# A change to a kernel

A Trainium2 kernel in raw Bass. Each change is traced through the code before it is run; then its result is given, and at the end why.

## The inputs

From the reference program:

~~~python
D_MODEL = 2048
BATCH = 1
SEQ = 256
DEPTH = 1
HEAD_DIM = 128
N_ATTN_HEADS = 8
ATTN_WIDTH = N_ATTN_HEADS * HEAD_DIM
N_CONV_GROUPS = 8
CONV_CH = N_CONV_GROUPS * HEAD_DIM
MIX_WIDTH = ATTN_WIDTH + CONV_CH
IN_COLS = 3 * ATTN_WIDTH + 2 * CONV_CH
CONV_K = 31
MOBA_BLOCK = 256
MOBA_TOPK = 3
Q_CHUNK = 128
D_FF = -(-8 * D_MODEL // (3 * 256)) * 256
N_MOD = 6
RMS_EPS = 1e-6
LN_EPS = 1e-5
NEG_INF = -1e30
CHUNK = 64
N_META = 16
D_ATTN = D_MODEL // 2
ATTN_HEADS = D_ATTN // HEAD_DIM
POOL_WINDOWS = (2, 4, 8, 16)
N_POOL_GROUPS = len(POOL_WINDOWS)
D_POOL = D_MODEL // 2
POOL_GROUP_DIM = D_POOL // N_POOL_GROUPS
D_FF_2 = 11 * D_MODEL // 4
CONV_WIDTH = 3
Q_BLOCK = 128
EPS = 1e-6
SPLIT_SIZES = (D_ATTN, D_ATTN, D_ATTN, ATTN_HEADS, D_POOL, D_MODEL, D_MODEL)
SPLIT_IDX = tuple(int(i) for i in np.cumsum(SPLIT_SIZES)[:-1])
D_IN = sum(SPLIT_SIZES)
F_OFF = 3 * D_ATTN
_drawn_inputs = setup_inputs
def setup_inputs(seed=0):
    out = dict(first_inputs(seed))
    for name, value in second_inputs(seed + 1).items():
        if name != "x":
            out[name + "_2"] = value
    return out
def setup_inputs(seed=0):
    import zlib
    import numpy as np
    out = dict(_drawn_inputs(seed))
    spreads = {}
    factors = {'mix_pre_g': 7.378,
     'mix_post_g': 7.185,
     'conv_b': 4.908,
     'conv_ln_g': 7.377,
     'conv_ln_b': 8.0,
     'ffn_pre_g': 5.957,
     'ffn_post_g': 7.903,
     'mix_pre_g_2': 3.217,
     'mix_post_g_2': 11.642,
     'ffn_pre_g_2': 9.057,
     'ffn_conv_b_2': 21.383,
     'ffn_post_g_2': 65.15}
    for name, (base, spread) in spreads.items():
        noise = np.random.default_rng([zlib.crc32(name.encode()), seed]).standard_normal(out[name].shape)
        drawn = base * np.exp(spread * noise) if base else spread * noise
        out[name] = __import__('jax').numpy.asarray(drawn.astype(out[name].dtype))
    for name, factor in factors.items():
        out[name] = (out[name] * factor).astype(out[name].dtype)
    return out
~~~

## The kernel

This version passes the check below. Parts that the changes do not touch are left out, as marked.

~~~python
import numpy as np
import concourse.bass as bass
from concourse import mybir
from contextlib import ExitStack, contextmanager
D = 2048
KT = D // 128
SEQ, META = 256, 16
ALL = SEQ + META
LIVE0 = META - 2
LIVE = ALL - LIVE0
HD, HEADS = 128, 8
DA = HD * HEADS
# ... lines 13 to 18 left out
MODS = 6
# ... lines 20 to 22 left out
LEAD = 3
# ... lines 24 to 26 left out
QSUM = sum(QW)
# ... lines 28 to 35 left out
TURN_ORDER = ["x", "x", "x"] + ["y", "y", "x"] + ["y", "x"] * 4 + ["y", "y"]
SUM_COLS = ((2, 128), (2, 128), (3, LIVE // 3), (2, 128))
# ... lines 38 to 63 stand in the diff
SB, ST = slice(META, ALL), slice(LIVE0, ALL)
SF = slice(META, ALL + 2)
ROW = 320
class Count:
    def __init__(self, start=0):
        self.c, self.i, self.per, self.c0 = start, None, 0, 0
    def enter(self, i, per):
        self.i, self.per, self.c0 = i, per, self.c
    def leave(self, trips):
        assert self.c - self.c0 == self.per, (self.c - self.c0, self.per)
        self.c, self.i = self.c0 + self.per * trips, None
    def at(self, mult=1, add=0):
        base = self.c * mult + add
        return base if self.i is None or not self.per else self.i * (self.per * mult) + base
    def div(self, d, mult, add):
        base = (self.c // d) * mult + add
        if self.i is None or not self.per:
            return base
        assert self.per % d == 0
        return self.i * (self.per // d * mult) + base
    def mod(self, d):
        assert self.i is None or self.per % d == 0
        return self.c % d
    def next(self, n=1, mult=1, add=0):
        self.c += n
        return self.at(mult, add)
# ... lines 90 to 114 left out
    for c, _ in counts:
# ... lines 116 to 118 left out
def build(nc, tokens, params, conv_taps, f_bias, ada_first, ada_w, w_in, w_out, w_gate, w_up, w_down, w_in_2, w_f_2,
# ... lines 120 to 123 left out
    with ctx:
# ... lines 125 to 132 left out
        def place(name, reg, off, shape, dt=f32):
            n = 4
            for s in shape[1:]:
                n *= s
            spans = {"hhi": ("hhi", "hlo")}.get(reg, (reg,))
            assert off + n <= sum(sizes[r] for r in spans), name
            return nc.alloc_sbuf_tensor_at(name, shape, dt, offset=base + region[reg] + off, align_bytes=4)
        def rows(name, reg, off, n, dt=f32r):
# ... lines 141 to 144 left out
        def sem(name):
            return ctx.enter_context(nc.semaphore(name))
# ... lines 147 to 149 left out
        xt = place("xt", "xt", 0, [128, KT, ALL])
# ... lines 151 to 169 left out
        sm1 = place("sm1", "r2", 22784, [128, 128 + SEQ])
        v_t1 = place("v_t1", "r2", 24832, [128, 2, 128])
        p_t1 = place("p_t1", "r2", 25856, [128, 384])
        sq_pair = [place(f"sq_pair{n}", reg, off, [128, 2, 2, SUM_W[n]])
                   for n, (reg, off) in enumerate((("r1", 0), ("r2", 27200), ("r3", 4352), ("r2", 29248)))]
        sq_sum = [place(f"sq_sum{n}", reg, off, [128, 2, SUM_W[n]])
                  for n, (reg, off) in enumerate((("r1", 4096), ("r2", 31296), ("r3", 0), ("r2", 33344)))]
# ... lines 177 to 183 stand in the diff
        hid_lo_b = place("hid_lo_b", "r3", 4288, [128, 4, SEQ], f32r)
        tg = place("tg", "r2", 20992, [128, 4, LIVE])
        tu = place("tu", "r2", 25120, [128, 4, LIVE])
        us = place("us", "r2", 20992, [128, 8, LIVE])
        sigg = place("sigg", "r2", 192, [128, 2, SEQ])
        tap_sum = place("tap_sum", "hlo", 16576, [128, 4, SEQ])
        tap_part = [place(f"tap_part{n}", "r2", off, [128, 4, SEQ]) for n, off in enumerate((33792, 27392))]
# ... lines 191 to 200 left out
        sm = place("sm", "r2", 23936, [128, QSUM])
# ... lines 202 to 217 left out
        pcol = sb("pcol", [128, 7, 128])
        cwt = sb("cwt", [128, AT, CONV_K])
        ident = sb("ident", [128, 128])
        ones = sb("ones", [128, 128])
# ... lines 222 to 228 left out
        mod = sb("mod", [128, MODS, KT])
        cact = sb("cact", [128, KT])
        coef = sb("coef", [128, 4, KT])
        bf = sb("bf", [HEADS, 1])
        mx = sb("mx", [128, 3])
        rs = sb("rs", [128, 3])
        col = sb("col", [128, 2, 3])
        bank = ctx.enter_context(nc.psum_tensor("bank", [128, 8, 512], f32))
        B_S, B_N, B_P, B_V = 4, 5, 6, 7
        adab, ccol, pscale = pcol[:, 0, 0:96], pcol[:, 0, 96:112], pcol[:, 0, 112:120]
        g_mix1, g_mixp1, g_ffn1, g_ffnp1 = (pcol[:, 1, 16 * n:16 * n + 16] for n in range(4))
# ... lines 240 to 250 left out
        c_loaded, rows_loaded = sem("c_loaded"), sem("rows_loaded")
        consts = sem("consts")
        cact_ready = sem("cact_ready")
        pre_loaded = [sem(f"pre_loaded{n}") for n in range(4)]
# ... lines 255 to 261 stand in the diff
        row_copied = sem("row_copied")
        pair_squared, pair_added = sem("pair_squared"), sem("pair_added")
        ada_sum, acc_summed = sem("ada_sum"), sem("acc_summed")
        mod_ready = sem("mod_ready")
        coef_ready, coef_first = sem("coef_ready"), sem("coef_first")
# ... lines 267 to 294 left out
        soft = sem("soft")
        p_masked = sem("p_masked")
        v_copied, p_exp = sem("v_copied"), sem("p_exp")
        p_ready = sem("p_ready")
# ... lines 299 to 326 left out
        def _(sp):
# ... lines 328 to 345 left out
            sp.dma_start(pcol[:, 0, :], params[:, 0, :]).then_inc(c_loaded, 16)
            def pre(i):
                if i >= 4:
                    sp.wait_ge(pre_used if KINDS[i - 4] == "S" else tile_used, NTH[i - 4] + 1)
                sp.dma_start(ada_pre[:, i % 4], ada_first[i]).then_inc(pre_loaded[i % 4], 16)
            def opened(q, g):
                half(block(w_in, q, (N_A if g % 2 else N_G) + g // 2))
            for i in range(7):
                pre(i)
            opened(0, 0)
            pre(7)
# ... lines 357 to 368 stand in the diff
                nums = [sp.snap(i + n) for n in (N_Q, N_K, N_V)]
# ... lines 370 to 430 left out
        def _(gp):
            gp.memset(ident[:, :], 0.0).then_inc(consts, 1)
            gp.memset(ones[:, :], 1.0).then_inc(consts, 1)
# ... lines 434 to 443 left out
            def ada_load(a):
                slot, (part, kt) = ADA_SLOT[a], ADA_ROW[a]
                before = [b for b in range(a) if ADA_SLOT[b] == slot]
                if before and before[-1] in SUMMED:
                    gp.wait_ge(row_added, SUMMED.index(before[-1]) + 1)
                elif before:
                    gp.wait_ge(ada_used, TIMED.index(before[-1]) + 1)
# ... lines 451 to 467 left out
            gp.memset(y[:, :, SB], 0.0).then_inc(y_zero, 1)
# ... lines 469 to 490 left out
            gp.memset(y[:, :, SB], 0.0).then_inc(y_zero, 1)
        @block.scalar
        def _(act):
            halves, done, banks = Count(), Count(RING), Banks()
            def convert():
                if halves.i is None and halves.c >= HALVES:
                    return
                slot = halves.mod(RING)
                act.wait_ge(raw_loaded[slot], halves.div(RING, 16, 16))
                act.wait_ge(half_used, halves.at(1, 1))
                act.activation(w_hi[:, slot], raw[:, slot], ACT.Copy).then_inc(hi_ready, 1)
                halves.next()
# ... lines 503 to 513 left out
            act.dma_start(xt[:, :, :].rearrange("p t n -> p (t n)"), tokens).then_inc(rows_loaded, 16)
            act.dma_start(pcol[:, 1:7, :], params[:, 1:7, :]).then_inc(rows_loaded, 16)
            act.dma_start(cwt[:, :, :], conv_taps).then_inc(rows_loaded, 16)
            act.dma_start(bf[:, :], f_bias).then_inc(rows_loaded, 16)
            def quarters(b, n):
                return bank[:, b, 0:512 if n == 4 else 256].rearrange("p (a b) -> p a b", a=n)
            act.wait_ge(c_loaded, 16)
# ... lines 521 to 527 stand in the diff
                act.activation(stat[:, 0:width], bank[:, B_N, 0:width], ACT.Sqrt, scale=1.0 / n,
                               bias=eps[:, 0:1] if n == D else eps[:, 1:2]).then_inc(root_ready, 1)
            def col_sqrt(step):
                n, w = SUM_COLS[step]
                act.wait_ge(sum_ready, step + 1)
                act.activation(col[0:w, 0, 0:n], bank[0:w, B_N, 0:n], ACT.Sqrt, scale=1.0 / D, bias=eps[0:w, 0:1])\
                   .then_inc(col_root, 1)
            def pair_square(step, j, src, added=None):
# ... lines 536 to 539 left out
                act.activation(sq_pair[step][:, j % 2], src, ACT.Square).then_inc(pair_squared, 1)
# ... lines 541 to 544 left out
            def next_h(step, squared, cols, gain):
# ... lines 546 to 558 left out
                act.activation(stat[:, 0:width], bank[:, B_N, 0:width], ACT.Copy).then_inc(quads_copied, 1)
                root(width, (quads_total, step + 1))
            def h_tile(kt, cols, shift=None):
                act.wait_ge(term_ready, terms.next())
                if shift is None:
                    act.activation(h1_hi[:, kt, :], y[:, kt, cols], ACT.Copy).then_inc(h_hi_ready, 1)
# ... lines 565 to 567 left out
            def copy_rows(n, b):
                act.activation(rows_sb[:, n % 2], bank[:, b, :], ACT.Copy).then_inc(row_copied, 1)
            def copy_first(q):
                act.wait_ge(pre_used, 4 * q + 4)
                act.activation(rows_pre[:, :], bank[:, B_V, :], ACT.Copy).then_inc(row_copied, 1)
            def h_tiles(q, ks):
                act.wait_ge(pre_mod, q + 1)
# ... lines 575 to 584 stand in the diff
            convert()
            h_tiles(0, (3,))
            for q in (1, 2):
# ... lines 588 to 590 left out
                for _ in range(2):
                    convert()
# ... lines 593 to 606 stand in the diff
                    act.wait_ge(ag_up, n)
                act.activation(sigg[:, :, :], both(b), ACT.Sigmoid).then_inc(ag_sig, 1)
# ... lines 609 to 615 left out
            def tap_unit(u):
                g, k = u // ACT_TAPS, u % ACT_TAPS
                j = DVE_TAPS + 1 + k
                if k == 0 and g:
                    act.wait_ge(taps_added, ACT_TAPS * g)
                if k > 2:
                    act.wait_ge(taps_added, u - 2)
                for t in range(4):
                    dst = tap_part[k % 2] if k else tap_sum
                    act.activation(dst[:, t, :], upad[:, 4 * g + t, j:j + SEQ], ACT.Copy,
                                   scale=cwt[:, 4 * g + t, j:j + 1]).then_inc(taps_ready, 1)
            def conv_units(step):
                nonlocal units
                if step in CONV_BEGIN:
                    begin_conv(CONV_BEGIN[step])
                for _ in range(CONV_UNITS[step]):
                    tap_unit(units)
                    units += 1
            for g in range(OPEN):
                act.wait_ge(half_used, done.next())
                if g % 2 == 0:
# ... lines 637 to 643 stand in the diff
                    act.activation(dst, src, ACT.Copy).then_inc(v_copied, 1)
                act.wait_ge(p_masked, masked.next())
                for rows, o, w, j in tiles:
                    act.activation(sm[0:rows, o:o + w], sm[0:rows, o:o + w], ACT.Exp, bias=mx[0:rows, j:j + 1],
                                   accum_out=rs[0:rows, j:j + 1]).then_inc(p_exp, 1)
            def copy_pt(parts):
                act.wait_ge(pt_done, pts.next())
                for dst, src in parts:
                    act.activation(dst, src, ACT.Copy).then_inc(pt_copied, 1)
            def round_out(a_hi, head, width):
                act.wait_ge(o_done, outs.next())
                act.activation(a_hi[:, ds(head), 0:width], bank[:, B_P:B_P + 1, 0:width], ACT.Copy).then_inc(o_hi, 1)
            def attend(n, pair, sm, exp_tiles, v_parts, pt_parts, a_hi, width):
                if n == 4:
                    copy_pt(pt_parts)
                if n == 5:
                    round_out(a_hi, pair * 2, width)
# ... lines 661 to 671 stand in the diff
                    round_out(a_hi, pair * 2 + 1, width)
            attend1 = lambda n, pair: attend(n, pair, sm1, [(128, 0, 128, 0), (128, 128, SEQ, 1)],
                                             [(v_t1[:, :, :], quarters(B_V, 2))],
                                             [(p_t1[:, :], bank[:, B_P, 0:384])], a1_hi, SEQ)
            def heads1(pair, last=False):
                body = 0 if pair is None else pair + 1
                for n in range(12):
                    convert()
                    if last and n == 11:
                        act.activation(warm[:, :], eps[:, 0:1], ACT.Silu)
                    if pair is None and n == 10:
# ... lines 683 to 689 stand in the diff
                    conv_units(OPEN + 12 * body + n)
                    if n in (5, 8, 11):
                        g = n // 4 - 1 + n // 11
                        act.wait_ge(half_used, done.next(4))
                        act.activation(qkv1[:, g], both(g), ACT.Copy).then_inc(bank_free[g], 1)
                    if last and n == 8:
                        for g in range(2):
                            act.wait_ge(cen_ready, 4 * g + 4)
                            act.activation(ln_sq[:, g], cv[:, 4 * g:4 * g + 4, :], ACT.Square).then_inc(ln_squared, 1)
# ... lines 699 to 705 left out
            for n in range(32):
# ... lines 707 to 711 left out
                if n < 2:
                    for t in range(4 * n, 4 * n + 4):
                        act.wait_ge(ln_term, t + 1)
                        act.activation(cv[:, t, :], cv[:, t, :], ACT.Silu, bias=lnb[:, t:t + 1]).then_inc(ln_silu, 1)
# ... lines 716 to 722 stand in the diff
                    act.wait_ge(mod_ready, 2)
                    act.activation(h_hi[0][:, :, ALL:ALL + 1], mod[:, 3].rearrange("p (t a) -> p t a", a=1), ACT.Copy)\
# ... lines 725 to 740 left out
            for j in range(LATE[0], 8):
                scale_y(y1[:, 2 * j, SB], both(j % 3)[:, 0], 2 * j, coef[:, 1]).then_inc(late_scaled, 1)
                scale_y(y1[:, 2 * j + 1, SB], both(j % 3)[:, 1], 2 * j + 1, coef[:, 1]).then_inc(bank_free[j % 3], 1)
# ... lines 744 to 750 left out
            def hid_round(t, hi=hid_hi):
                for o in range(2):
                    act.wait_ge(hid_ready, hids.next())
                    act.activation(hi[:, t + o], hid[:, t + o], ACT.Copy).then_inc(hid_hi_ready, 1)
# ... lines 755 to 779 left out
            def up1(i, b, t, hi=hid_hi):
                for o in range(2):
                    act.wait_ge(bank_free[b + o], banks.read)
                    act.activation(hi[:, t + o], hid[:, t + o], ACT.Copy).then_inc(hid_hi_ready, 1)
            def tap(dst, slot, i, b, t, first):
                for o in range(2):
                    ch = i * 4 + (t + o + first)
                    act.wait_ge(bank_free[b + o], banks.read)
                    act.activation(dst[:, t + o:t + o + 1, :], us[:, slot + o:slot + o + 1, 0:SEQ], ACT.Identity,
                                   scale=pcol[:, 4, ds(ch)], bias=pcol[:, 3, ds(ch)]).then_inc(tap_ready, 1)
# ... lines 790 to 979 left out
            def out_scaled(b, tile):
                for o in range(2):
                    act.activation(y2[:, ds(tile + o), ST], bank[:, b + o:b + o + 1, 0:LIVE], ACT.Copy,
                                   scale=g_mixp2[:, ds(tile + o)]).then_inc(bank_free[b + o], 1)
# ... lines 984 to 994 left out
        def _(dve):
            halves, done, banks = Count(), Count(RING), Banks()
            def convert():
                if halves.i is None and halves.c >= HALVES:
                    return
                slot = halves.mod(RING)
                dve.wait_ge(hi_ready, halves.at(1, 1))
                dve.tensor_tensor(w_lo[:, slot], raw[:, slot], fp(w_hi[:, slot]), ALU.subtract).then_inc(lo_ready, 1)
                halves.next()
# ... lines 1004 to 1015 left out
            dve.memset(rs[:, :], 0.0).then_inc(half_used, RING)
# ... lines 1017 to 1025 left out
            def finish_first(q):
                dve.wait_ge(ada_sum, parts_done.next())
                dve.tensor_tensor(mod[:, 0, 4 * q:4 * q + 4], bank[:, B_V, 496:500], adab[:, 4 * q:4 * q + 4],
                                  ALU.add).then_inc(pre_mod, 1)
            def shift_term(kt):
                dve.scalar_tensor_tensor(out=y[:, ds(kt), SB], in0=xt[:, ds(kt), SB], scalar=coef[:, 0, ds(kt)],
                                         in1=rstd[:, 0:SEQ].rearrange("p (a n) -> p a n", a=1),
                                         op0=ALU.mult, op1=ALU.mult).then_inc(term_ready, 1)
# ... lines 1034 to 1055 left out
            def next_x(step, src, cols, h_cols=None, gain=None, late=()):
                width = cols.stop - cols.start
                def normed(p):
                    if p >= LATE[step]:
                        dve.wait_ge(*late[p - LATE[step]])
                    dve.tensor_tensor(src[:, 2 * p:2 * p + 2, cols], src[:, 2 * p:2 * p + 2, cols], two(bank[:, B_N], width),
                                      ALU.mult).then_inc(y_normed, 1)
# ... lines 1063 to 1068 left out
                for q in range(4):
# ... lines 1070 to 1074 left out
                    for p in pairs:
                        dve.wait_ge(y_normed, 8 * step + p + 1)
                        dve.tensor_tensor(xt[:, 2 * p:2 * p + 2, cols], xt[:, 2 * p:2 * p + 2, cols],
                                          src[:, 2 * p:2 * p + 2, cols], ALU.add).then_inc(x_ready, 1)
# ... lines 1079 to 1094 left out
            dve.wait_ge(rows_loaded, 64)
            def scale_tile(kt):
                i = [n for n in range(len(KINDS)) if KINDS[n] == "C"][kt]
                dve.wait_ge(pre_loaded[i % 4], 16 * (i // 4 + 1))
                dve.tensor_tensor_reduce(out=ada_pre[:, i % 4], in0=ada_pre[:, i % 4], in1=c_row[:, :], scale=1.0,
# ... lines 1100 to 1130 stand in the diff
            scale_tile(3)
            y_tile(3)
            h_low(3)
            for q in (1, 2):
# ... lines 1135 to 1146 left out
                finish_first(q)
                scale_tile(4 * q + 3)
                y_tile(4 * q + 3)
# ... lines 1150 to 1178 stand in the diff
                dve.wait_ge(conv_begun, 4 * g + n % 4 + 1)
                if n >= 4:
                    dve.wait_ge(conv_step, 1 + i - 3)
                dve.scalar_tensor_tensor(out=cv[:, t, :], in0=upad[:, t, j:j + SEQ], scalar=cwt[:, t, j:j + 1],
                                         in1=cv[:, t, :], op0=ALU.mult, op1=ALU.add).then_inc(conv_step, 1)
# ... lines 1184 to 1190 left out
            def conv_join(g):
                dve.wait_ge(taps_added, ACT_TAPS * g + ACT_TAPS - 1)
# ... lines 1193 to 1195 left out
            rows, slot_loads = Count(SUMMED_4), [Count() for _ in range(ADA_RING)]
            for a in range(3 * KT):
                slot_loads[ADA_SLOT[a]].next()
            summed = 0
            def early_row(first=False):
                nonlocal summed
                a = SUMMED[summed]
                slot, kt = ADA_SLOT[a], ADA_ROW[a][1]
                dve.wait_ge(ada_loaded[slot], 16 * (a // ADA_RING + 1))
# ... lines 1205 to 1210 stand in the diff
                                                  in1=acc[:, :], op0=ALU.mult, op1=ALU.add)
                op.then_inc(row_added, 1)
                summed += 1
            def ada_row(dst, slot, kt):
                dve.wait_ge(ada_loaded[slot], slot_loads[slot].next(1, 16))
                dve.wait_ge(row_added, rows.at())
                dve.scalar_tensor_tensor(out=dst[:, :], in0=ada_raw[:, slot], scalar=cact[:, ds(kt)],
                                         in1=dst[:, :], op0=ALU.mult, op1=ALU.add).then_inc(row_added, 1)
                rows.next()
# ... lines 1220 to 1243 left out
            scored, soft_n, exped, outs = (Count() for _ in range(4))
            def softmax_max(sm, parts, tiles, rows):
# ... lines 1246 to 1250 left out
                for o, w, src in parts:
                    dve.scalar_tensor_tensor(out=sm[0:rows, o:o + w], in0=src, scalar=SCALE, in1=bias[0:rows, o:o + w],
                                             op0=ALU.mult, op1=ALU.add).then_inc(soft, 1)
                dve.wait_ge(soft, soft_n.next(len(parts)))
                for o, w, j in tiles:
                    dve.reduce_max(mx[0:rows, j:j + 1], sm[0:rows, o:o + w], AX.X).then_inc(soft, 1)
                dve.wait_ge(soft, soft_n.next(len(tiles)))
                n = len(tiles)
                dve.tensor_scalar(mx[0:rows, 0:n], mx[0:rows, 0:n], -1.0, None, ALU.mult).then_inc(p_masked, 1)
            def softmax_norm(sm, tiles, rows):
                n = len(tiles)
# ... lines 1262 to 1268 stand in the diff
                dve.wait_ge(o_hi, outs.next())
                dve.tensor_tensor(a_lo[:, ds(head), 0:width], bank[:, B_P:B_P + 1, 0:width],
                                  fp(a_hi[:, ds(head), 0:width]), ALU.subtract).then_inc(o_lo, 1)
            def attend(n, pair, sm, parts, tiles, rows, a_hi, a_lo, width):
# ... lines 1273 to 1281 left out
            def fold(a, b):
                dve.tensor_tensor(ln_sum[:, :, :], a, b, ALU.add).then_inc(ln_added, 1)
                dve.wait_ge(ln_added, folds.next())
                dve.tensor_tensor(ln_sum[:, 0:2, :], ln_sum[:, 0:2, :], ln_sum[:, 2:4, :], ALU.add).then_inc(ln_added, 1)
                folds.next()
            for body in range(4):
                for n in range(12):
# ... lines 1289 to 1291 left out
                    if body and n not in (3, 7):
                        attend1(n, body - 1)
                    if body == 0 and n == 11:
                        dve.wait_ge(consts, 8)
                    if body == 1 and n == 2:
                        finish(2)
                        dve.wait_ge(mod_ready, 1)
# ... lines 1299 to 1304 stand in the diff
                        fold(cv[:, 0:4, :], cv[:, 4:8, :])
                    if body == 3 and n == 9:
                        dve.wait_ge(ln_squared, 2)
                        fold(ln_sq[:, 0], ln_sq[:, 1])
                    if body == 3 and n == 7:
                        dve.wait_ge(mu_sum, 1)
                        dve.tensor_scalar(stat[:, 0:SEQ], bank[:, B_N, 0:SEQ], 1.0 / DA, None, ALU.mult).then_inc(stat_ready, 1)
# ... lines 1312 to 1314 left out
                    if body == 3 and n == 11:
                        inverse(SEQ)
                        for t in range(AT):
                            dve.scalar_tensor_tensor(out=cv[:, t, :], in0=cv[:, t, :], scalar=lng[:, t:t + 1],
                                                     in1=rstd[:, 0:SEQ], op0=ALU.mult, op1=ALU.mult).then_inc(ln_term, 1)
                done.next(12)
            added = 0
            for n in range(32):
# ... lines 1323 to 1345 left out
                if n == 28:
# ... lines 1347 to 1349 left out
                    dve.scalar_tensor_tensor(out=coef[:, 2], in0=mod[:, 4], scalar=1.0, in1=g_ffn1,
                                             op0=ALU.add, op1=ALU.mult).then_inc(coef_ready, 1)
# ... lines 1352 to 1393 left out
            def first1():
# ... lines 1395 to 1399 left out
                def terms(q):
                    for kt in range(4 * q, 4 * q + 4):
                        dve.scalar_tensor_tensor(out=y[:, kt, SB], in0=xt[:, kt, SB], scalar=coef[:, 2, kt:kt + 1],
                                                 in1=rstd2[:, 0:SEQ], op0=ALU.mult, op1=ALU.mult).then_inc(term_ready, 1)
# ... lines 1404 to 1645 left out
            def mix(body):
# ... lines 1647 to 1651 left out
                for o in range(2):
                    dve.wait_ge(bank_free[b + o], banks.read)
                    dve.tensor_tensor(gp_s[:, o:o + 1], gp_s[:, o:o + 1], ga_s[:, o:o + 1], ALU.add).then_inc(m_ready, 1)
# ... lines 1655 to 1694 left out
            for m, (c, t) in enumerate(TURNS):
# ... lines 1696 to 1698 left out
                dve.scalar_tensor_tensor(out=part, in0=bank[:, m % 4, :], scalar=col[:, 1, t:t + 1], in1=part,
                                         op0=ALU.mult, op1=ALU.add).then_inc(out_ready, 1)
        @block.tensor
        def _(pe):
# ... lines 1703 to 1727 left out
            def quarter(q, x_hi, x_lo, cols, n_kt=KT, kt0=0, ready=None):
                if ready is not None:
                    pe.wait_ge(ready[0], ready[1] + 4 * q + 4)
                half(lambda kt: x_hi[:, kt, cols], lambda kt: x_lo[:, kt, cols],
                     range(kt0 + 4 * q, kt0 + 4 * q + 4), cols.stop - cols.start, q == 0, q == n_kt // 4 - 1)
# ... lines 1733 to 1739 stand in the diff
                slot = ADA_SLOT[a]
                pe.wait_ge(ada_loaded[slot], 16 * (a // ADA_RING + 1))
                ada_products(ada_raw, slot, ADA_ROW[a][1], b).then_inc(ada_used, 1)
# ... lines 1743 to 1754 left out
            def piece(p):
                i, q, pc = [n for n in range(len(KINDS)) if KINDS[n] == "S"][p], p // 4, p % 4
                pe.wait_ge(pre_loaded[i % 4], 16 * (i // 4 + 1))
                if q and pc == 0:
                    pe.wait_ge(pre_mod, q)
                for r in range(4):
                    kt = 4 * pc + r
                    mm = pe.matmul(bank[32 * r:32 * r + 32, B_V, :],
                                   cact[:, kt:kt + 1].to_broadcast([128, 32]), ada_pre[:, i % 4, 512 * r:512 * r + 512],
                                   start=pc == 0, stop=pc == 3)
                mm.then_inc(pre_used, 1)
# ... lines 1766 to 1771 left out
            def opened(g, q):
                slot = halves.mod(RING)
                b = OPEN_BANK[g]
                pe.wait_ge(lo_ready, halves.at(1, RING + 1))
                for k in range(4):
                    kt = 4 * q + k
                    pe.wait_ge(h_ready, kt + 1)
                    for o in range(2):
                        wh = w_hi[:, slot, k, o * 128:o * 128 + 128]
                        wl = w_lo[:, slot, k, o * 128:o * 128 + 128]
                        dst, first, end = bank[:, b, 256 * o:256 * o + 256], kt == 0 and o == 0, kt == KT - 1
                        pe.matmul(dst, wh, h1_hi[:, kt, :], start=first, stop=False, skip_group_check=True)
                        pe.matmul(dst, wh, h1_lo[:, kt, :], start=False, stop=False, skip_group_check=True)
                        mm = pe.matmul(dst, wl, h1_hi[:, kt, :], start=False, stop=end, skip_group_check=True)
                mm.then_inc(half_used, 1)
                halves.next()
            for n in range(4):
                for k in range(4):
# ... lines 1790 to 1801 stand in the diff
            pe.wait_ge(root_ready, 1)
            for q in (1, 2):
                piece(4 * q)
                opened(0, q - 1)
                piece(4 * q + 1)
                opened(1, q - 1)
                opened(2, q - 1)
                piece(4 * q + 2)
                opened(3, q - 1)
                piece(4 * q + 3)
                opened(4, q - 1)
# ... lines 1813 to 1824 stand in the diff
            ada = 0
            for g in range(OPEN):
                if g == 2:
                    pe.wait_ge(ag_sig, 1)
                if g >= 2:
                    ada_row(ada, B_N)
# ... lines 1831 to 1841 left out
            def turn_p(n_tiles, parts):
                pe.wait_ge(p_ready, probs_n.next(n_tiles))
                for dst, src in parts:
                    rows = src.shape[0]
# ... lines 1846 to 1890 left out
            def sum_rows(n):
                pe.wait_ge(row_added, n)
                for g in range(4):
                    mm = pe.matmul(bank[32 * g:32 * g + 32, 3, :], ones[:, 0:32], acc[:, 512 * g:512 * g + 512],
                                   start=False, stop=True)
                mm.then_inc(acc_summed, 1)
            for body in range(4):
                v_ready = used[2]
                for n in range(12):
                    if body == 0 and n == 0:
                        pe.wait_ge(ag_sig, 3)
                    if body == 0 and n == 4:
                        pe.wait_ge(ag_up, 3)
                    if body == 0 and n == 8:
# ... lines 1905 to 1918 stand in the diff
                        pe.wait_ge(ln_added, 2 if n == 7 else 4)
                        for t in range(2):
                            mm = pe.matmul(bank[:, B_N, 0:SEQ], ones[:, :], ln_sum[:, t, :], start=t == 0, stop=t == 1)
# ... lines 1922 to 1978 left out
            def turn_x(m):
                if m >= 3:
                    pe.wait_ge(x_copied, m - 2)
                turn(X_BANKS[m % 3], xt, *TURNS[m]).then_inc(x_turned, 1)
# ... lines 1983 to 2159 left out
def first_parts(w):
    shift = w[:, :D].reshape(4, 4, 128, 4, 512).transpose(3, 0, 2, 1, 4).reshape(KT, 128, D)
    scale = w[:, D:2 * D].T.reshape(KT, 128, D)
# ... lines 2163 to 2202 left out
~~~

## The check

Each version is built for the chip and then run in the instruction-level simulator with its race detector on. The run must end, and the outputs must be finite and agree with the reference within bounds. A version can fail by a data race, a semaphore race, a deadlock, NaN or inf, wrong values, a read of memory that it has not written, or a refusal by the build. The simulator fills memory that was never written with NaN and refuses most reads of bytes that still belong to an earlier tile. The race detector takes semaphore waits and drains, with what follows from them, as order. Queue order serves between TensorE's matmuls and transposes, except in the row-tile case below; on another engine it does not order a compute instruction's write after an earlier compute instruction's read, whatever the distance. It also counts as data races, when nothing orders them, two engines on one PSUM bank and 32-partition quadrant, reads included; two matmuls from different row tiles of one tiling mode into one bank and quadrant; and two Pool instructions in which different Q7 cores both read or both write the same 16 partitions, the cores being counted from each operand's start partition. A wait on an engine's compute instruction covers its earlier compute instructions. Most reads of SBUF or PSUM bytes last written under another tensor's name are refused, padding included.

## Change 1, to the kernel above

~~~diff
--- before.py
+++ after.py
@@ -38,26 +38,27 @@
 ADA_ROW = [(part, a) for part in range(2, 6) for a in range(KT)]
 ADA_RING = 3
 ADA_SLOT = [a % 3 for a in range(3 * KT)] + [a % 2 for a in range(KT)]
-ADA_HEADS = (range(10), (0, 3, 6, 9), (0, 3, 6, 9), (7, 10))
-ADA_HEADS_ROWS = (1, 2, 2, 1)
+ADA_HEADS = (tuple(range(10)), (0, 0, 4, 4, 9, 9), (0, 0, 4, 4, 9, 9), (5, 7, 9, 11))
+ADA_HEADS_ADDED = ((), (2, 6), (2, 6), ())
 OPEN = 8
 OPEN_BANK = (5, 4, 2, 3, 0, 1, 6, 7)
-KINDS = "SSCSCSCC" * 3 + "SSSSCCCC"
+KINDS = "SCSCSSCC" + "SSCSCSCC" * 3
+LOADED = {1: (1,), 2: (2,), 3: (3, 4), 4: (5,), 5: (6,), 6: (7, 8), 7: (9,)}
 NTH = [KINDS[:i].count(KINDS[i]) for i in range(len(KINDS))]
 ADA_OUT = (5, 8)
-ADA_ADDED = (2, 4, 6, 8, 10, 12, 14, 16, 18, 20, 21, 22)
-SUMMED = [a for a in range(2 * KT + 2, 4 * KT) if a not in (2 * KT + 4, 2 * KT + 6)]
+ADA_ADDED = (6, 8, 10, 12, 14, 16, 18, 19, 20, 21)
+SUMMED = [a for a in range(4 * KT) if KT < a < 2 * KT and a % 8 in (2, 5) or a == 2 * KT + 5 or a >= 2 * KT + 7]
 TIMED = [a for a in range(4 * KT) if a not in SUMMED]
+SUMMED_3 = sum(a < 2 * KT for a in SUMMED)
 SUMMED_4 = sum(a < 3 * KT for a in SUMMED)
-ACT_TAPS = 20
+ACT_TAPS = 22
 DVE_TAPS = CONV_K - 1 - ACT_TAPS
 CONV_STEPS = 4 * DVE_TAPS + ACT_TAPS
-CONV_OPS = (0, 0, 0, 0, 1, 2, 3, 3, 3, 4, 3, 4, 3, 4, 3, 4, 3, 4, 2, 2, 3, 2, 2, 4, 2, 2, 3, 2,
-            2, 4, 2, 2, 3, 2, 2, 4, 2, 2, 3, 2, 2, 4, 2, 2, 3, 3, 2, 2, 2, 0, 0, 0, 0, 0, 0, 0)
-CONV_UNITS = (0, 0, 0, 0, 0, 2, 1, 1, 1, 1, 2, 1, 1, 1, 1, 1, 1, 1, 1, 1, 1, 0, 2, 0, 0, 2, 1, 1,
-              1, 1, 0, 1, 1, 1, 1, 0, 1, 1, 1, 0, 2, 0, 1, 1, 1, 1, 0, 1, 0, 0, 0, 0, 0, 0, 0, 0)
-SOFT_STEPS = 1 + 2 + 1
-CONV_BEGIN = {4: 0, 22: 1}
+CONV_OPS = (0, 0, 0, 0, 1, 2, 3, 3, 3, 3, 4, 3, 3, 3, 4, 3, 3, 3, 2, 2, 3, 2, 1, 3, 2, 1, 1, 3,
+            3, 3, 2, 2, 3, 2, 1, 3, 2, 1, 1, 3, 3, 3, 2, 2, 3, 2, 2, 2, 2, 0, 0, 0, 0, 0, 0, 0)
+CONV_UNITS = (0, 0, 0, 0, 2, 1, 1, 1, 1, 1, 1, 2, 1, 1, 2, 1, 1, 2, 0, 2, 0, 1, 1, 0, 2, 0, 1, 1,
+              1, 1, 1, 1, 1, 1, 1, 1, 0, 0, 2, 0, 2, 1, 1, 1, 1, 0, 1, 1, 0, 0, 0, 0, 0, 0, 0, 0)
+CONV_BEGIN = {4: 0, 21: 1}
 W_OUT_ORDER = [(j, 0) for j in range(3)] + [(j, q) for j in range(3) for q in (2, 3)] + [(j, 1) for j in range(3)] \
     + [(j, q) for j in range(3, 8) for q in range(4)]
 GROUP_END = [max(n for n, (g, _) in enumerate(W_OUT_ORDER) if g == j) for j in range(8)]
@@ -177,7 +178,6 @@
         ln_sum = place("ln_sum", "r2", 33792, [128, 4, SEQ])
         ln_sq = place("ln_sq", "r1", 0, [128, 2, 4, SEQ])
         sq_four = place("sq_four", "r2", 4096, [128, 4, 4, SEQ])
-        sq_all = place("sq_all", "r2", 20480, [128, 4, SEQ])
         sq2 = place("sq2", "r3", 29856, [128, 2, LIVE])
         x_t = place("x_t", "r3", 8448, [128, 2, D])
         hid_hi_b = place("hid_hi_b", "r3", 192, [128, 4, SEQ], f32r)
@@ -255,7 +255,7 @@
         pre_used, tile_used = sem("pre_used"), sem("tile_used")
         c_spread, c_copied = sem("c_spread"), sem("c_copied")
         pre_mod = sem("pre_mod")
-        four_squared, four_added, four_summed = sem("four_squared"), sem("four_added"), sem("four_summed")
+        four_squared, four_summed = sem("four_squared"), sem("four_summed")
         ag_sig, ag_up = sem("ag_sig"), sem("ag_up")
         ada_loaded = [sem(f"ada_loaded{n}") for n in range(ADA_RING)]
         ada_used, row_added = sem("ada_used"), sem("row_added")
@@ -357,12 +357,13 @@
             for q in range(1, 4):
                 for n in range(8):
                     pre(8 * q + n)
-                    if 0 < n < 7:
+                    if q < 3 and 0 < n < 7:
                         opened(q - 1, n)
+                    if q == 3:
+                        for m in LOADED.get(n, ()):
+                            opened(max(m - 7, 0) if m > 6 else 2, min(m, 7))
                 if q < 3:
                     opened(q, 0)
-            for q in range(3):
-                opened(q, 7)
             for g in range(8):
                 opened(3, g)
             with loop(sp, 4, (halves, 12)) as i:
@@ -521,7 +522,6 @@
             act.activation(cact[:, :], ccol, ACT.Silu).then_inc(cact_ready, 1)
             act.wait_ge(consts, 5)
             act.activation(warm[:, :], eps[:, 0:1], ACT.Sqrt)
-            act.wait_ge(rows_loaded, 64)
             terms = Count()
             def root(width, ready, n=D):
                 act.wait_ge(*ready)
@@ -575,10 +575,11 @@
                 for k in ks:
                     h_tile(4 * q + k, SB, mod[:, 0])
             for n in range(4):
-                act.activation(sq_four[:, n], xt[:, 4 * n:4 * n + 4, SB], ACT.Square).then_inc(four_squared, 1)
-            for n in range(4):
                 act.wait_ge(c_spread, n + 1)
                 act.activation(c_row[:, 512 * n:512 * n + 512], bank[:, n, :], ACT.Copy).then_inc(c_copied, 1)
+            act.wait_ge(rows_loaded, 64)
+            for n in range(4):
+                act.activation(sq_four[:, n], xt[:, 4 * n:4 * n + 4, SB], ACT.Square).then_inc(four_squared, 1)
             root(SEQ, (four_summed, 1))
             copy_first(0)
             h_tiles(0, (0, 1, 2))
@@ -593,14 +594,18 @@
                 h_tiles(q, (0, 1, 2))
                 convert()
                 h_tiles(q, (3,))
-            for _ in range(3):
+            for _ in range(5):
                 convert()
             copy_first(3)
-            for k in range(4):
-                convert()
-                h_tiles(3, (k,))
+            convert()
+            h_tiles(3, (0, 1))
+            for _ in range(2):
+                convert()
+            h_tiles(3, (2,))
+            convert()
+            h_tiles(3, (3,))
             done.next(3 * OPEN)
-            for _ in range(LEAD + 2):
+            for _ in range(LEAD):
                 convert()
             def gate_sigmoid(b, n):
                 if n:
@@ -637,7 +642,7 @@
                     gate_sigmoid(OPEN_BANK[g], g // 2)
                 convert()
                 conv_units(g)
-            vs, masked, pts, outs, inverted = (Count() for _ in range(5))
+            vs, masked, pts, outs = Count(), Count(), Count(), Count()
             def exps(sm, tiles, v_parts):
                 act.wait_ge(v_done, vs.next())
                 for dst, src in v_parts:
@@ -661,11 +666,6 @@
                     act.wait_ge(v_done, vs.at(1, 1))
                 if n in (2, 6):
                     exps(sm, exp_tiles, v_parts)
-                if n in (3, 7) and sm is sm1:
-                    act.wait_ge(soft, inverted.next(SOFT_STEPS))
-                    for rows, o, w, j in exp_tiles:
-                        act.activation(sm[0:rows, o:o + w], sm[0:rows, o:o + w], ACT.Copy, scale=rs[0:rows, j:j + 1])\
-                           .then_inc(p_ready, 1)
                 if n == 8:
                     copy_pt(pt_parts)
                 if n == 9:
@@ -683,7 +683,7 @@
                         act.wait_ge(ada_used, KT)
                         copy_rows(2, B_N)
                     if last and n == 1:
-                        act.wait_ge(ada_used, 2 * KT)
+                        act.wait_ge(acc_summed, 1)
                         copy_rows(3, 3)
                     if pair is not None:
                         attend1(n, pair)
@@ -716,7 +716,7 @@
                         act.wait_ge(ln_silu, t + 1)
                         act.activation(c_hi[:, t, SB], cv[:, t, :], ACT.Copy).then_inc(mix_hi, 1)
                 if n == 25:
-                    act.wait_ge(acc_summed, 1)
+                    act.wait_ge(acc_summed, 2)
                     act.wait_ge(mod_ready, 1)
                     copy_rows(4, 3)
                 if n == 12:
@@ -1100,31 +1100,25 @@
                                          scalar=0.0, op0=ALU.mult, op1=ALU.add,
                                          accum_out=mod[:, 1, kt:kt + 1]).then_inc(tile_used, 1)
                 dve.wait_ge(tile_used, kt + 1)
-                dve.tensor_scalar(coef[:, 3, kt:kt + 1], mod[:, 1, kt:kt + 1], adab[:, KT + kt:KT + kt + 1], 1.0, ALU.add, ALU.add)\
-                   .then_inc(coef_first, 1)
-                dve.wait_ge(coef_first, 2 * kt + 1)
-                dve.tensor_tensor(coef[:, 0, kt:kt + 1], coef[:, 3, kt:kt + 1], g_mix1[:, kt:kt + 1], ALU.mult)\
-                   .then_inc(coef_first, 1)
+                dve.scalar_tensor_tensor(out=coef[:, 0, kt:kt + 1], in0=mod[:, 1, kt:kt + 1], scalar=coef[:, 3, kt:kt + 1],
+                                         in1=g_mix1[:, kt:kt + 1], op0=ALU.add, op1=ALU.mult).then_inc(coef_first, 1)
             def y_tile(kt):
-                dve.wait_ge(coef_first, 2 * kt + 2)
+                dve.wait_ge(coef_first, kt + 2)
                 shift_term(kt)
             def h_low(kt):
                 h_rest(kt, SB, mod[:, 0])
-            for n in range(1, 4):
-                dve.wait_ge(four_squared, n + 1)
-                if n > 1:
-                    dve.wait_ge(four_added, n - 1)
-                dve.tensor_tensor(sq_all[:, :, :], sq_four[:, 0] if n == 1 else sq_all[:, :, :], sq_four[:, n], ALU.add)\
-                   .then_inc(four_added, 1)
+            dve.wait_ge(c_loaded, 16)
+            dve.tensor_scalar(coef[:, 3], adab[:, KT:2 * KT], 1.0, None, ALU.add).then_inc(coef_first, 1)
             dve.wait_ge(c_copied, 4)
+            dve.wait_ge(coef_first, 1)
             scale_tile(0)
             scale_tile(1)
             inverse(SEQ)
             y_tile(0)
             y_tile(1)
+            finish_first(0)
             scale_tile(2)
             y_tile(2)
-            finish_first(0)
             for k in range(3):
                 h_low(k)
             convert()
@@ -1150,29 +1144,31 @@
                 convert()
                 for k in range(4):
                     h_low(4 * q + k)
-            for _ in range(3):
-                convert()
+            convert()
             scale_tile(12)
             y_tile(12)
-            convert()
-            finish_first(3)
+            for _ in range(3):
+                convert()
             scale_tile(13)
             y_tile(13)
-            h_low(12)
-            convert()
-            h_low(13)
+            for _ in range(2):
+                convert()
+            finish_first(3)
             scale_tile(14)
             y_tile(14)
+            h_low(12)
+            h_low(13)
             convert()
-            h_low(14)
+            convert()
             scale_tile(15)
             y_tile(15)
+            h_low(14)
             convert()
             h_low(15)
             done.next(3 * OPEN)
             dve.wait_ge(h_ready, KT)
             dve.memset(upad[:, :, 0:CONV_K - 1], 0.0).then_inc(conv_step, 1)
-            for _ in range(LEAD + 2):
+            for _ in range(LEAD):
                 convert()
             def conv_tap(g, n):
                 j, t, i = 1 + n // 4, 4 * g + n % 4, 4 * DVE_TAPS * g + n
@@ -1205,6 +1201,8 @@
                 if summed:
                     dve.wait_ge(row_added, summed)
                 if first:
+                    if summed:
+                        dve.wait_ge(acc_summed, 1)
                     op = dve.tensor_scalar(acc[:, :], ada_raw[:, slot], cact[:, kt:kt + 1], None, ALU.mult)
                 else:
                     op = dve.scalar_tensor_tensor(out=acc[:, :], in0=ada_raw[:, slot], scalar=cact[:, kt:kt + 1],
@@ -1262,7 +1260,7 @@
                 dve.wait_ge(p_exp, exped.next(n))
                 dve.reciprocal(rs[0:rows, 0:n], rs[0:rows, 0:n]).then_inc(soft, 1)
                 dve.wait_ge(soft, soft_n.next())
-                for o, w, j in tiles if sm is not sm1 else ():
+                for o, w, j in tiles:
                     dve.tensor_scalar(sm[0:rows, o:o + w], sm[0:rows, o:o + w], rs[0:rows, j:j + 1], None, ALU.mult)\
                        .then_inc(p_ready, 1)
             def out_rest(a_hi, a_lo, head, width):
@@ -1299,6 +1297,8 @@
                         dve.tensor_tensor(coef[:, 1], mod[:, 2], g_mixp1, ALU.mult).then_inc(coef_ready, 1)
                     if body == 3 and n == 4:
                         finish(3, 3)
+                    if n in ADA_HEADS_ADDED[body]:
+                        early_row(summed == 0)
                     conv_ops(OPEN + 12 * body + n)
                     if body == 3 and n == 5:
                         dve.wait_ge(taps_added, 2 * ACT_TAPS)
@@ -1733,7 +1733,7 @@
             def ada_products(rows, slot, kt, b):
                 for g in range(4):
                     mm = pe.matmul(bank[32 * g:32 * g + 32, b, :], cact[:, kt:kt + 1].to_broadcast([128, 32]),
-                                   rows[:, slot, 512 * g:512 * g + 512], start=kt == 0, stop=kt == KT - 1)
+                                   rows[:, slot, 512 * g:512 * g + 512], start=kt == 0, stop=kt == KT - 1 and b == B_N)
                 return mm
             def ada_row(n, b):
                 a = TIMED[n]
@@ -1790,12 +1790,15 @@
                     mm = pe.matmul(bank[:, n, 128 * k:128 * k + 128],
                                    cact[:, 4 * n + k:4 * n + k + 1].to_broadcast([128, 128]), ident[:, :], start=True, stop=True)
                 mm.then_inc(c_spread, 1)
-            for n in range(3):
-                piece(n)
-            pe.wait_ge(four_added, 3)
-            for t in range(4):
-                mm = pe.matmul(bank[:, B_N, 0:SEQ], ones[:, :], sq_all[:, t, :], start=t == 0, stop=t == 3)
+            piece(0)
+            piece(1)
+            for n in range(4):
+                pe.wait_ge(four_squared, n + 1)
+                for t in range(4):
+                    mm = pe.matmul(bank[:, B_N, 0:SEQ], ones[:, :], sq_four[:, n, t, :], start=n == 0 and t == 0,
+                                   stop=n == 3 and t == 3)
             mm.then_inc(four_summed, 1)
+            piece(2)
             piece(3)
             pe.wait_ge(spread_ready, 5)
             turn_first(0)
@@ -1813,12 +1816,18 @@
                 turn_first(q)
                 opened(5, q - 1)
                 opened(6, q - 1)
-            for n in range(4):
-                piece(12 + n)
-                opened(n, 2)
+            piece(12)
+            opened(0, 2)
+            piece(13)
+            opened(1, 2)
+            opened(2, 2)
+            piece(14)
+            opened(3, 2)
+            piece(15)
+            opened(4, 2)
             turn_first(3)
-            for g in (4, 5, 6):
-                opened(g, 2)
+            opened(5, 2)
+            opened(6, 2)
             pe.wait_ge(pre_mod, 4)
             for q in range(3):
                 opened(7, q)
@@ -1905,14 +1914,15 @@
                         pe.wait_ge(ag_up, 4)
                     if body == 1 and n == 1:
                         turn_rows(2, B_N)
+                    if body == 3 and n == 0:
+                        sum_rows(SUMMED_3)
                     if body == 3 and n == 3:
                         turn_rows(3, 3)
                     if body == 3 and n == 5:
                         pe.wait_ge(mod_ready, 2)
-                    if n in ADA_HEADS[body]:
-                        for _ in range(ADA_HEADS_ROWS[body]):
-                            ada_row(ada, 3 if body else B_N)
-                            ada += 1
+                    for _ in range(ADA_HEADS[body].count(n)):
+                        ada_row(ada, 3 if body else B_N)
+                        ada += 1
                     if body:
                         attend1(n, v_ready)
                     if body == 3 and n in (7, 10):
~~~

### Trace

1. Hunks in order.
   - Constants: ADA_HEADS, ADA_HEADS_ADDED, KINDS, LOADED, ADA_ADDED, SUMMED, SUMMED_3, ACT_TAPS 20→22, the conv tables; SOFT_STEPS is dropped.
   - `sq_all` and semaphore `four_added` are dropped.
   - SP: opening weight loads are reordered for q=3.
   - ACT: the `rows_loaded` wait and the squares move; the q=3 converts are reordered; the sm1 scaling is dropped; waits on `acc_summed` become 1 and 2.
   - DVE: `coef[:, 3]` is written at once, `coef_first` is recounted, q=3 is reordered, early rows run in bodies 1 and 2, sm1 is normalised.
   - PE: the `stop` flag, `sq_four` matmuls into B_N (bank 5), piece and `opened` order, `sum_rows(SUMMED_3)`, ada_row counts.

2. Do PE and SP agree on half order? PE takes (g 0..6, q=0), (0..6, 1), (0..6, 2), then `opened(7, q)` three times. SP issues h0..h6, h7 at the end of q=1, h8..h13, then h14. At q=3, LOADED gives m=1..6 as (2,1)..(2,6), then m=7,8,9 as (0,7), (1,7), (2,7). The orders match at halves 14..23.

3. Does the 4-slot `ada_pre` ring block? New i=0..7 are S0 C0 S1 C1 S2 S3 C2 C3. `pre(4)` waits for piece 0, `pre(5)` for scale 0, `pre(6)` for piece 1, `pre(7)` for scale 1. PE runs pieces 0 and 1, then waits on `four_squared`, which ACT gives after `c_copied`, needing only the spreads. Pieces 2 and 3 (i=4,5) then have their loads. DVE runs scale 0 and 1, `inverse`, `y_tile` 0 and 1, then `finish_first(0)`, which needs pieces 0..3 and none of scale 2. No cycle.

4. Is q=3 a cycle?
   - ACT converts 9, then LEAD=3; before it was 7, then 5. DVE is the same: 1+3+2+2+1=9, then 3. Both total 12.
   - With 24 halves at `done.next(3 * OPEN)`, 15 come before. ACT takes halves 15..19, then `copy_first(3)`, which needs piece 15. PE reaches piece 15 after consuming h14..h17 and can still consume h18.
   - DVE converts 15, scales tile 12 (i=26), converts 16..18, scales tile 13 (i=28, issued after piece 12), converts 19 and 20, then calls `finish_first(3)`. Half 20 is converted on ACT straight after `copy_first(3)`, ahead of `h_tiles(3, (0, 1))`, which waits `pre_mod` 4.
   - ACT's two converts, 21 and 22, follow tiles 12 and 13. DVE has `h_low(12)`, `h_low(13)`, then the same two converts. Tile 14 needs `y_tile(14)`, already issued. Half 23 comes before tile 15 on ACT, and `y_tile(15)` before it on DVE. `opened(7, q)` needs only kt below 12.
   - Piece 15 is i=29, loaded behind h19, whose raw slot needs an early low part. RING's value is left out; any value from about 3 up closes this.

5. `sq_four` matmuls: `start=n == 0 and t == 0`, stop at n=3, t=3; 16 products of fp32 [128,256] into B_N, interrupting the bank 7 piece group only in time. ACT squares after `rows_loaded`, and PE waits n+1 before each. `ones` is covered because ACT passed `consts` 5 before squaring. The DVE sum is gone and with it every printed use of `four_added`. Clean.

6. `coef_first`: the bulk write gives 1, and each scale_tile gives 1 more, so `y_tile(kt)` at kt+2 is exact (2 at kt=0, 17 at kt=15). DVE waits `c_loaded` before reading adab and `coef_first` 1 before using `coef[:, 3]` as a scalar; the per-op DRAIN does not make a same-engine read-after-write safe, as the Trainium skill's VectorE page says. (mod+(adab+1))*g is the old value.

7. Row accounting. SUMMED = 18, 21, 26, 29, 37, 39..63; SUMMED_3=4, SUMMED_4=14. TIMED has 34 rows.
   - PE takes 6 in the opening and 10 in body 0, which is KT. Bodies 1 and 2 take six each, rows 16..31 without the four. Body 3 takes 32..35, and ADA_OUT takes 36 and 38. Total 34.
   - DVE early rows: body 1 n=2,6 and body 2 n=2,6 give four. ADA_ADDED has ten entries, 37 and 39..47. Total 14.

8. Can the ring of three `ada_raw` slots lock? Load 21 waits `row_added` 1 (DVE body 1, n=2). Row 24 (PE body 2, n=0) waits row 21 (body 1, n=6). Row 32 waits row 29 (body 2, n=6), and PE uses it at body 3, n=5. Load 39 waits row 36 (PE n=5) and DVE uses it at n=8. Load 41 waits row 38 (PE n=8), used at n=12. All go forward.

9. Bank 3: row 16 has kt=0 and starts the group; `stop` stays off for bank 3. `sum_rows(4)` at body 3, n=0 adds the column sums with start=False over set has_written bits, as the PSUM page describes, and stops. ACT copies after `acc_summed` 1, PE turns at n=3, DVE finishes at n=4, and PE waits `mod_ready` 2 at n=5 before row 32 starts part 4. No overlap.

10. Is `acc` safe? Its first write moves to body 1. In early_row, the first row of part 4 waits `row_added` 4 and, with `summed` nonzero, `acc_summed` 1, so PE's read is over. The placement of `acc`, the loop call that passes `first` there, and any part 5 wait on `acc_summed` are left out. No fault shows in what is printed.

11. Softmax: `soft_n.next()` waits for the reciprocal, then DVE scales both sm1 tiles and raises `p_ready` twice, as ACT did. ACT's next write of `rs` waits `p_masked`, a later DVE instruction. The removed `soft` wait on ACT has no leftover.

12. Conv: DVE_TAPS=8, CONV_STEPS=54. CONV_OPS reaches 54 at step 23 and 108 at step 48. CONV_UNITS reaches 22 at step 22 and 44 at step 47. Both tables have 56 entries. Unit 22 runs at step 24, after DVE's step 23 closes group 0. DVE's wait for `taps_added` 44 falls at step 49. Taps are j=0, 1..8 and 9..30. The order inside `conv_ops` is left out; at an even spread ACT stays about one unit ahead (step 35: 12 units, 10.6 adds), inside the slack of three.

13. Weighing: every printed count closes and no cycle appears. The riskiest new access is the rewrite of `acc` for part 4 after the part 3 sum, closed by `dve.wait_ge(acc_summed, 1)`. The remaining doubt is the earlier lifetime of `acc`, in lines not shown. The forecast is a pass.

Verdict before the run: it passes the check (chance of passing: 77 in 100).

### Result

The version passed the check. It also gave the right result on a Trainium2 chip.

## Why change 1 passed

A near version failed with a data race:

~~~text
RaceCondition: Single-core race (core 0)
READ(pcol) without proper synchronization with prior op WRITE(pcol) that updates c_loaded to 16, but this READ only waited on c_loaded >= 0. The prior op is SDMA packets on HWDGE queue of SP (qSPDynamicHW) engines 0,1,2,3,4,5,6,7,8,9,10,11,12,13,14,15 (#0 on engine 0).
Prior Instruction I-131 :  SP DMACopy out=[dt.float32@pcol_set:[[896, 128], [1, 128]]] in=[dt.float32@in_params_set:[[896, 128], [1, 128]]] queue=qSPDynamicHW mode=Copy oob_is_err=True cce_op=AluOpType.bypass single_packet=False ant_dge_precooked=True  update:S[c_loaded]+=16
[cut]
~~~

From that version to this one:

~~~diff
--- before.py
+++ after.py
@@ -59,5 +59,5 @@
 CONV_UNITS = (0, 0, 0, 0, 2, 1, 1, 1, 1, 1, 1, 2, 1, 1, 2, 1, 1, 2, 0, 2, 0, 1, 1, 0, 2, 0, 1, 1,
               1, 1, 1, 1, 1, 1, 1, 1, 0, 0, 2, 0, 2, 1, 1, 1, 1, 0, 1, 1, 0, 0, 0, 0, 0, 0, 0, 0)
-CONV_BEGIN = {4: 0, 22: 1}
+CONV_BEGIN = {4: 0, 21: 1}
 W_OUT_ORDER = [(j, 0) for j in range(3)] + [(j, q) for j in range(3) for q in (2, 3)] + [(j, 1) for j in range(3)] \
     + [(j, q) for j in range(3, 8) for q in range(4)]
@@ -1108,4 +1108,5 @@
             def h_low(kt):
                 h_rest(kt, SB, mod[:, 0])
+            dve.wait_ge(c_loaded, 16)
             dve.tensor_scalar(coef[:, 3], adab[:, KT:2 * KT], 1.0, None, ALU.add).then_inc(coef_first, 1)
             dve.wait_ge(c_copied, 4)
@@ -1733,5 +1734,5 @@
                 for g in range(4):
                     mm = pe.matmul(bank[32 * g:32 * g + 32, b, :], cact[:, kt:kt + 1].to_broadcast([128, 32]),
-                                   rows[:, slot, 512 * g:512 * g + 512], start=kt == 0, stop=kt == KT - 1)
+                                   rows[:, slot, 512 * g:512 * g + 512], start=kt == 0, stop=kt == KT - 1 and b == B_N)
                 return mm
             def ada_row(n, b):
~~~

The place to check is the new bulk write of `coef[:, 3]`. `adab` is `pcol[:, 0, 0:96]`, filled by SP's `sp.dma_start(pcol[:, 0, :], params[:, 0, :]).then_inc(c_loaded, 16)`.

In the kernel before the change, DVE read `adab` inside `scale_tile`, after `dve.wait_ge(c_copied, 4)`. ACT raises `c_copied` only after its own `act.wait_ge(c_loaded, 16)`, so the load was ordered through ACT. The change moves the read ahead of the `c_copied` wait. The earlier `dve.wait_ge(rows_loaded, 64)` stands for the three other ACT loads and `pcol[:, 1:7, :]`, not row 0.

The near version lacks `dve.wait_ge(c_loaded, 16)` there. Its message names a READ of `pcol` that "only waited on c_loaded >= 0" against SP's DMACopy. The reader is cut off, but of the lines that differ only the added wait concerns `c_loaded`: it stands just before this `tensor_scalar`, and DVE's later reads of `adab` come after the `c_copied` wait. The other two differing lines, `CONV_BEGIN` and the `stop` flag, do not touch row 0 of `pcol`. The added line gives the full 16.

The message sets the update to 16 against a wait of 0, and the Trainium skill's DMA page gives the rule: only the full increment of 16 means the data has landed. Inside DVE, `dve.wait_ge(coef_first, 1)` then orders the bulk write before its use as a scalar, and `coef_first` at `kt + 2` matches one bulk increment plus one per tile.

The trace in hindsight. Step 6 decided it: it names the `c_loaded` wait before `adab` and the `coef_first` counts, 2 at kt=0 and 17 at kt=15. It does not say that the old cover was `c_copied`, now behind the read, and step 13 ranks `acc` as riskier. Recounted, SUMMED has 30 rows, TIMED 34, and the conv tables reach 108 and 44.

Step 4 rests on left-out lines for "15 come before" and for RING ("about 3 up" is a guess). Step 10 rests on them for the place of `acc` and the `first` call, and step 12 for the order in `conv_ops`. The pass settles these doubts for this version in the simulator, and the chip run gave the right result.

To carry over. When a read of DMA-loaded bytes is moved ahead of a wait that covered the load only through another engine, check that a wait ahead of the read still covers that load: one for the load's own semaphore at its full count, as here, or one for a signal that another engine raises after its own such wait.
